# Feed-forward activation transposes moved from TensorE to VectorE 32×32 squares, with pairwise buffers, new semaphores and a new plan

A Trainium2 kernel in raw Bass, reviewed for correctness before it was run.

## The reference

~~~python
import math
import jax, jax.numpy as jnp
from jax import lax
import numpy as np
D_MODEL = 1024
BATCH = 1
SEQ = 256
DEPTH = 2
N_MIXERS = 2
MIX_WIDTH = 2 * D_MODEL
EPS = 1e-6
MEM_LEN = 256
MEM_HEADS = 4
MEM_WIDTH = MIX_WIDTH // 4
MEM_HEAD_DIM = MEM_WIDTH // MEM_HEADS
SSD_HEAD_DIM = 64
SSD_INNER = MIX_WIDTH - MEM_WIDTH
SSD_HEADS = SSD_INNER // SSD_HEAD_DIM
SSD_GROUPS = 4
SSD_HEADS_PER_GROUP = SSD_HEADS // SSD_GROUPS
SSD_STATE = 128
SSD_CONV = 4
SSD_CHUNK = 128
SSD_CONV_DIM = SSD_INNER + 2 * SSD_GROUPS * SSD_STATE
SSD_IN = SSD_INNER + SSD_CONV_DIM + SSD_HEADS + MEM_WIDTH
SB_HEAD_DIM = 128
SB_WIDTH = MIX_WIDTH - MEM_WIDTH
SB_HEADS = SB_WIDTH // SB_HEAD_DIM
SB_BLOCK = 128
SB_IN = 3 * SB_WIDTH + MEM_WIDTH
FFN_HIDDEN = ((-(-8 * D_MODEL // 3) + 255) // 256) * 256
N_SSD_LAYERS = (DEPTH + 1) // 2
N_SB_LAYERS = DEPTH // 2
kernel_name = "hybrid_ssd_stickbreak_memxattn_trunk"
def _rmsnorm(x, g):
    xf = x.astype(jnp.float32)
    y = xf * lax.rsqrt(jnp.mean(xf * xf, axis=-1, keepdims=True) + EPS)
    return (y * g.astype(jnp.float32)).astype(x.dtype)
def _swiglu(h, w_gate_up, w_down):
    g, u = jnp.split(h @ w_gate_up, 2, axis=-1)
    return (jax.nn.silu(g) * u) @ w_down
def _memory_attention(q, mem_n, w_kv, q_g, k_g):
    b, s = q.shape[:2]
    m = mem_n.shape[1]
    q = _rmsnorm(q.reshape(b, s, MEM_HEADS, MEM_HEAD_DIM), q_g)
    k, v = jnp.split(mem_n @ w_kv, 2, axis=-1)
    k = _rmsnorm(k.reshape(b, m, MEM_HEADS, MEM_HEAD_DIM), k_g)
    v = v.reshape(b, m, MEM_HEADS, MEM_HEAD_DIM)
    scores = jnp.einsum("bshd,bmhd->bhsm", q, k).astype(jnp.float32) * (MEM_HEAD_DIM ** -0.5)
    p = jax.nn.softmax(scores, axis=-1).astype(v.dtype)
    o = jnp.einsum("bhsm,bmhd->bshd", p, v)
    return o.reshape(b, s, MEM_WIDTH)
def _causal_depthwise_conv(u, w, bias):
    c = u.shape[-1]
    out = lax.conv_general_dilated(
        u, w[:, None, :].astype(u.dtype), window_strides=(1,),
        padding=[(SSD_CONV - 1, 0)], dimension_numbers=("NWC", "WIO", "NWC"),
        feature_group_count=c)
    return out + bias
def _ssd_chunked(xs, dt, a, bm, cm):
    b, s = xs.shape[:2]
    nc = s // SSD_CHUNK
    L, G, R, P, N = SSD_CHUNK, SSD_GROUPS, SSD_HEADS_PER_GROUP, SSD_HEAD_DIM, SSD_STATE
    f32 = jnp.float32
    xdt = (xs.astype(f32) * dt[..., None]).reshape(b, nc, L, G, R, P)
    da = (dt * a).reshape(b, nc, L, G, R)
    bm = bm.astype(f32).reshape(b, nc, L, G, N)
    cm = cm.astype(f32).reshape(b, nc, L, G, N)
    cs = jnp.cumsum(da, axis=2)
    causal = jnp.tril(jnp.ones((L, L), dtype=bool))[:, :, None, None]
    seg = jnp.where(causal, cs[:, :, :, None] - cs[:, :, None, :], -jnp.inf)
    w_intra = jnp.einsum("bclgn,bcsgn->bclsg", cm, bm)[..., None] * jnp.exp(seg)
    y_diag = jnp.einsum("bclsgr,bcsgrp->bclgrp", w_intra, xdt)
    decay_to_end = jnp.exp(cs[:, :, -1:] - cs)
    chunk_states = jnp.einsum("bclgn,bclgr,bclgrp->bcgrpn", bm, decay_to_end, xdt)
    chunk_decay = jnp.exp(cs[:, :, -1])
    def step(state, inp):
        st, dec = inp
        return state * dec[..., None, None] + st, state
    h0 = jnp.zeros((b, G, R, P, N), f32)
    _, h_in = lax.scan(step, h0, (jnp.moveaxis(chunk_states, 1, 0), jnp.moveaxis(chunk_decay, 1, 0)))
    h_in = jnp.moveaxis(h_in, 0, 1)
    y_off = jnp.einsum("bclgn,bcgrpn->bclgrp", cm, h_in) * jnp.exp(cs)[..., None]
    return (y_diag + y_off).reshape(b, s, SSD_HEADS, P)
def _ssd_mix(h, mem_n, w_in, conv_w, conv_b, dt_bias, a_log, d_skip, norm_g, w_out,
             mem_w_kv, mq_g, mk_g):
    b, s, _ = h.shape
    proj = h @ w_in
    z, xbc, dt_raw, q_mem = jnp.split(
        proj, [SSD_INNER, SSD_INNER + SSD_CONV_DIM, SSD_INNER + SSD_CONV_DIM + SSD_HEADS], axis=-1)
    xbc = jax.nn.silu(_causal_depthwise_conv(xbc, conv_w, conv_b))
    xs, bm, cm = jnp.split(xbc, [SSD_INNER, SSD_INNER + SSD_GROUPS * SSD_STATE], axis=-1)
    dt = jax.nn.softplus(dt_raw.astype(jnp.float32) + dt_bias.astype(jnp.float32))
    a = -jnp.exp(a_log.astype(jnp.float32))
    xs = xs.reshape(b, s, SSD_HEADS, SSD_HEAD_DIM)
    y = _ssd_chunked(xs, dt, a,
                     bm.reshape(b, s, SSD_GROUPS, SSD_STATE),
                     cm.reshape(b, s, SSD_GROUPS, SSD_STATE))
    y = y + d_skip.astype(jnp.float32)[:, None] * xs.astype(jnp.float32)
    y = y.reshape(b, s, SSD_INNER) * jax.nn.silu(z.astype(jnp.float32))
    gs = SSD_INNER // SSD_GROUPS
    y = _rmsnorm(y.reshape(b, s, SSD_GROUPS, gs), norm_g.reshape(SSD_GROUPS, gs))
    y = y.reshape(b, s, SSD_INNER).astype(h.dtype)
    o_mem = _memory_attention(q_mem, mem_n, mem_w_kv, mq_g, mk_g)
    return jnp.concatenate([y, o_mem], axis=-1) @ w_out
def _stick_breaking(q, k, v):
    seq = q.shape[1]
    scale = SB_HEAD_DIM ** -0.5
    outs = []
    for blk in range(seq // SB_BLOCK):
        t0 = blk * SB_BLOCK
        end = t0 + SB_BLOCK
        qb, kb, vb = q[:, t0:end], k[:, :end], v[:, :end]
        z = jnp.einsum("bthd,bshd->bhts", qb, kb).astype(jnp.float32) * scale
        causal = jnp.arange(end)[None, :] < jnp.arange(t0, end)[:, None]
        log_1m = jnp.where(causal, jax.nn.log_sigmoid(-z), 0.0)
        log_survive = lax.cumsum(log_1m, axis=3, reverse=True) - log_1m
        w = jnp.where(causal, jnp.exp(jax.nn.log_sigmoid(z) + log_survive), 0.0)
        outs.append(jnp.einsum("bhts,bshd->bthd", w.astype(vb.dtype), vb))
    return jnp.concatenate(outs, axis=1)
def _sb_mix(h, mem_n, w_in, q_g, k_g, w_out, mem_w_kv, mq_g, mk_g):
    b, s, _ = h.shape
    q, k, v, q_mem = jnp.split(h @ w_in, [SB_WIDTH, 2 * SB_WIDTH, 3 * SB_WIDTH], axis=-1)
    shp = (b, s, SB_HEADS, SB_HEAD_DIM)
    q = _rmsnorm(q.reshape(shp), q_g)
    k = _rmsnorm(k.reshape(shp), k_g)
    o = _stick_breaking(q, k, v.reshape(shp)).reshape(b, s, SB_WIDTH)
    o_mem = _memory_attention(q_mem, mem_n, mem_w_kv, mq_g, mk_g)
    return jnp.concatenate([o, o_mem], axis=-1) @ w_out
def setup_inputs(seed: int = 0) -> dict:
    key = jax.random.key(seed)
    ks = jax.random.split(key, 24)
    nrm = jax.random.normal
    res_scale = 1.0 / math.sqrt(2 * DEPTH)
    dt = jnp.exp(jax.random.uniform(ks[10], (N_SSD_LAYERS, SSD_HEADS))
                 * (math.log(0.1) - math.log(0.001)) + math.log(0.001))
    return {
        "x": nrm(ks[0], (BATCH, SEQ, D_MODEL), jnp.float32),
        "mem": nrm(ks[1], (BATCH, MEM_LEN, D_MODEL), jnp.float32),
        "mix_norm_g": 1.0 + 0.02 * nrm(ks[2], (DEPTH, D_MODEL)),
        "ffn_norm_g": 1.0 + 0.02 * nrm(ks[3], (DEPTH, D_MODEL)),
        "mem_norm_g": 1.0 + 0.02 * nrm(ks[4], (D_MODEL,)),
        "mem_w_kv": nrm(ks[5], (DEPTH, D_MODEL, 2 * MEM_WIDTH)) * D_MODEL ** -0.5,
        "mem_q_norm_g": 1.0 + 0.02 * nrm(ks[6], (DEPTH, MEM_HEAD_DIM)),
        "mem_k_norm_g": 1.0 + 0.02 * nrm(ks[7], (DEPTH, MEM_HEAD_DIM)),
        "ssd_w_in": nrm(ks[8], (N_SSD_LAYERS, D_MODEL, SSD_IN)) * D_MODEL ** -0.5,
        "ssd_conv_w": nrm(ks[9], (N_SSD_LAYERS, SSD_CONV, SSD_CONV_DIM)) * SSD_CONV ** -0.5,
        "ssd_conv_b": 0.02 * nrm(ks[11], (N_SSD_LAYERS, SSD_CONV_DIM)),
        "ssd_dt_bias": dt + jnp.log(-jnp.expm1(-dt)),
        "ssd_a_log": jnp.log(jax.random.uniform(ks[12], (N_SSD_LAYERS, SSD_HEADS), minval=1.0, maxval=16.0)),
        "ssd_d": 1.0 + 0.02 * nrm(ks[13], (N_SSD_LAYERS, SSD_HEADS)),
        "ssd_norm_g": 1.0 + 0.02 * nrm(ks[14], (N_SSD_LAYERS, SSD_INNER)),
        "ssd_w_out": nrm(ks[15], (N_SSD_LAYERS, MIX_WIDTH, D_MODEL)) * MIX_WIDTH ** -0.5 * res_scale,
        "sb_w_in": nrm(ks[16], (N_SB_LAYERS, D_MODEL, SB_IN)) * D_MODEL ** -0.5,
        "sb_q_norm_g": 1.0 + 0.02 * nrm(ks[17], (N_SB_LAYERS, SB_HEAD_DIM)),
        "sb_k_norm_g": 1.0 + 0.02 * nrm(ks[18], (N_SB_LAYERS, SB_HEAD_DIM)),
        "sb_w_out": nrm(ks[19], (N_SB_LAYERS, MIX_WIDTH, D_MODEL)) * MIX_WIDTH ** -0.5 * res_scale,
        "ffn_w_gate_up": nrm(ks[20], (DEPTH, D_MODEL, 2 * FFN_HIDDEN)) * D_MODEL ** -0.5,
        "ffn_w_down": nrm(ks[21], (DEPTH, FFN_HIDDEN, D_MODEL)) * FFN_HIDDEN ** -0.5 * res_scale,
    }
def reference(x, mem, mix_norm_g, ffn_norm_g, mem_norm_g, mem_w_kv, mem_q_norm_g, mem_k_norm_g,
              ssd_w_in, ssd_conv_w, ssd_conv_b, ssd_dt_bias, ssd_a_log, ssd_d, ssd_norm_g, ssd_w_out,
              sb_w_in, sb_q_norm_g, sb_k_norm_g, sb_w_out, ffn_w_gate_up, ffn_w_down):
    mem_n = _rmsnorm(mem, mem_norm_g)
    for i in range(DEPTH):
        j = i // N_MIXERS
        h = _rmsnorm(x, mix_norm_g[i])
        if i % N_MIXERS == 0:
            mix = _ssd_mix(h, mem_n, ssd_w_in[j], ssd_conv_w[j], ssd_conv_b[j], ssd_dt_bias[j],
                           ssd_a_log[j], ssd_d[j], ssd_norm_g[j], ssd_w_out[j],
                           mem_w_kv[i], mem_q_norm_g[i], mem_k_norm_g[i])
        else:
            mix = _sb_mix(h, mem_n, sb_w_in[j], sb_q_norm_g[j], sb_k_norm_g[j], sb_w_out[j],
                          mem_w_kv[i], mem_q_norm_g[i], mem_k_norm_g[i])
        x = x + mix
        x = x + _swiglu(_rmsnorm(x, ffn_norm_g[i]), ffn_w_gate_up[i], ffn_w_down[i])
    return x
_drawn_inputs = setup_inputs
def setup_inputs(seed=0):
    import zlib
    import numpy as np
    out = dict(_drawn_inputs(seed))
    spreads = {}
    factors = {'mix_norm_g': 3.895,
     'ffn_norm_g': 5.524,
     'mem_norm_g': 8.0,
     'mem_q_norm_g': 8.0,
     'mem_k_norm_g': 8.0,
     'ssd_conv_b': 4.892,
     'ssd_d': 180.96,
     'ssd_norm_g': 6.254,
     'sb_q_norm_g': 93.487,
     'sb_k_norm_g': 35.147}
    for name, (base, spread) in spreads.items():
        noise = np.random.default_rng([zlib.crc32(name.encode()), seed]).standard_normal(out[name].shape)
        drawn = base * np.exp(spread * noise) if base else spread * noise
        out[name] = __import__('jax').numpy.asarray(drawn.astype(out[name].dtype))
    for name, factor in factors.items():
        out[name] = (out[name] * factor).astype(out[name].dtype)
    return out
~~~

## The kernel before

This version passed the check below.

Parts that the change does not touch are left out, as marked.

~~~python
from contextlib import ExitStack
import concourse.bass as bass
from concourse import mybir
P = 128
SEQ, D, MEM = 256, 1024, 256
TOK = SEQ // P
KT = D // P
MIX = 2 * D
MEM_W = MIX // 4
MEM_HEADS = 4
INNER = MIX - MEM_W
GROUPS, STATE, HP = 4, 128, 64
HEADS = INNER // HP
HPG = HEADS // GROUPS
GW = INNER // GROUPS
CONV = 4
CONV_DIM = INNER + 2 * GROUPS * STATE
SB_HEADS = INNER // P
FFN = ((-(-8 * D // 3) + 255) // 256) * 256
EPS = 1e-6
FT = CONV_DIM // P
MT = MIX // P
HT = FFN // P
SCALE = float(P) ** -0.5
RING = 4
COLS = 512
UNIT_KT = 4
QM0 = INNER + CONV_DIM
DTQ = (HEADS + MEM_W) // 2
XB = INNER
IN0 = [("B", XB + INNER, COLS), ("dtq0", QM0, DTQ), ("dtq1", QM0 + DTQ, DTQ),
       ("C", XB + INNER + COLS, COLS),
       ("xs0", XB, COLS), ("xs1", XB + COLS, COLS), ("xs2", XB + 2 * COLS, COLS),
       ("km0", 0, COLS), ("vm0", MEM_W, COLS), ("km1", 0, COLS), ("vm1", MEM_W, COLS),
       ("z0", 0, COLS), ("z1", COLS, COLS), ("z2", 2 * COLS, COLS)]
IN1 = [("qm1", 3 * INNER, COLS)] + [(f"k{j}", INNER + j * COLS, COLS) for j in range(3)] + \
      [b for j in range(3) for b in ((f"q{j}", j * COLS, COLS), (f"v{j}", 2 * INNER + j * COLS, COLS))]
FFN_BLOCKS = FFN // 256
OUT0_ROWS = [12, 0, 14, 2, 4, 6, 8, 10]
OUT1_ROWS = [12, 14, 0, 2, 4, 6, 8, 10]
DOWN_ROWS = list(range(0, HT, 2))
U_IN0 = 0
U_OUT0 = U_IN0 + 2 * len(IN0)
U_FFN0 = U_OUT0 + len(OUT0_ROWS)
U_DOWN0 = U_FFN0 + 2 * FFN_BLOCKS
U_IN1 = U_DOWN0 + len(DOWN_ROWS)
U_OUT1 = U_IN1 + 2 * len(IN1)
U_FFN1 = U_OUT1 + len(OUT1_ROWS)
U_DOWN1 = U_FFN1 + 2 * FFN_BLOCKS
UNITS = U_DOWN1 + len(DOWN_ROWS)
U_SEG = 17
A_IN0 = 0
A_OUT0 = A_IN0 + len(IN0)
A_FFN0 = A_OUT0 + 2
A_DOWN0 = A_FFN0 + FFN_BLOCKS
A_IN1 = A_DOWN0 + 2
A_OUT1 = A_IN1 + len(IN1)
A_FFN1 = A_OUT1 + 2
A_DOWN1 = A_FFN1 + FFN_BLOCKS
GC = [(g, c) for g in range(GROUPS) for c in range(TOK)]
HEAD_NORMS = ["qm0", "km0", "km1", "qm1", "k0", "k1", "k2", "q0", "q1", "q2"]
PLAN = {u: [] for u in range(-1, UNITS)}
def _plan():
# ... lines 64 to 74 left out
    at(1, ("par", 1))
    at(4, ("dt",))
    at(6, ("cs",))
    at(7, ("hT", "qm0", 0), ("hT", "qm0", 1))
    at(8, ("memsq",))
    at(12, ("memnorm",))
    at(8, ("csT",))
    for i, u in enumerate((2, 8, 10, 12, 14)):
        for h in range(2):
            at(u + (h if i else 3 * h), ("xb", i, h))
            if i >= 3:
                continue
            at((u if i else 6) + h + 1, ("silu", i, h))
        if i == 0:
            at(7, ("memT", 0, 0), ("memT", 0, 1))
# ... lines 90 to 95 left out
        if i >= 3:
            at(u + 1, ("xsn", i - 3, 0), ("xsn", i - 3, 1), ("silu", i, 0))
            if i == 3:
                at(u + 2, ("silu", i, 1))
    at(16, ("silu", 4, 1))
    at(17, ("xsn", 2, 0), ("xsn", 2, 1))
    at(17, ("hT", "km0", 0), ("hT", "km0", 1))
    for i in range(len(GC) + 2):
        if 1 <= i <= len(GC):
            at(U_SEG + i, ("seg", *GC[i - 1]), ("segm", *GC[i - 1]))
        if i >= 2:
            g, c = GC[i - 2]
            at(U_SEG + i, ("yd", g, c))
            at(U_SEG + i, ("yo", g) if c else ("st", g))
    def memory_attention(l, u_scores, u_p, u_o):
        for u, (hp, t) in zip(u_scores, [(0, 0), (0, 1), (1, 0), (1, 1)]):
            at(u, ("sc", l, hp, t))
            at(u + 1, ("pn", l, hp, t))
        for hp in range(2):
            at(u_p[2 * hp], ("pT", l, 2 * hp))
            at(u_p[2 * hp + 1], ("pT", l, 2 * hp + 1))
            at(u_o[hp], ("mo", l, hp))
        for steps in PLAN.values():
            if ("mo", l, 0) in steps and ("pT", l, 2) in steps:
                assert steps.index(("mo", l, 0)) < steps.index(("pT", l, 2))
    memory_attention(0, (21, 22, 23, 24), (23, 24, 26, 27), (26, 28))
    at(25, ("gate", 0))
    at(27, ("yT", 0), ("yT", 1), ("gate", 1))
    at(28, ("yT", 2))
    at(29, ("hT", "km1", 0), ("hT", "km1", 1))
    at(31, *[("yT", j) for j in range(3, 6)])
    input_transposes(U_FFN0 - 1, 1)
    for l, u in ((0, U_FFN0), (1, U_FFN1)):
        for j in range(FFN_BLOCKS):
            at(u + 2 * j + 2, ("ffnT", l, j))
    input_transposes(U_IN1 - 1, 2)
    u = block_end("v0") + 1
    pairs = SB_HEADS // 2
    for i in range(pairs + 1):
        if i < pairs:
            at(u + 2 * i, ("z", 2 * i), ("z", 2 * i + 1))
            at(u + 2 * i + 1, ("zd", 2 * i), ("zd", 2 * i + 1))
        if i > 0:
            b = 2 * i - 1
            at(u + 2 * i, ("sps", b), ("C", b - 1), ("C", b))
            at(u + 2 * i + 1, ("O", b - 1), ("O", b))
    for n in ("qm1", "k0", "k1", "k2", "q0", "q1", "q2"):
        at(block_end(n) + 2, ("hT", n, 0), ("hT", n, 1))
    k = block_end("qm1") + 4
    memory_attention(1, (k, k + 2, k + 2, k + 4), (k + 5, k + 5, k + 8, k + 8), (k + 6, k + 12))
    for n in HEAD_NORMS:
        at(block_end("dtq1" if n == "qm0" else n) + 1, ("hn", n))
    input_transposes(U_FFN1 - 1, 3)
_plan()
NO_BANK = ("gate", "silu", "seg", "segm", "pn", "dt", "memsq", "memnorm", "sps", "zd", "hn")
EARLY, MIDDLE = ("seg", "pn", "zd", "sps", "hn"), ("segm",)
USES = {s: i for i, s in enumerate(s for u in sorted(PLAN) for s in PLAN[u] if s[0] not in NO_BANK)}
NAT = {"B": ("xb", 0, 1), "qm0": ("hT", "qm0", 1), "C": ("xb", 1, 1), "xs0": ("xb", 2, 1),
       "xs1": ("xb", 3, 1), "xs2": ("xb", 4, 1), "km0": ("hT", "km0", 1), "km1": ("hT", "km1", 1)}
NAT.update({n: ("hT", n, 1) for n in ("qm1", "k0", "k1", "k2", "q0", "q1", "q2")})
NAT_ORDER = list(NAT)
assert HEAD_NORMS == [n for n in NAT_ORDER if n[0] in "kq"]
CONV_TILES = [12, 16, 0, 4, 8]
def trunk(nc, x, mem, mix_norm_g, ffn_norm_g, mem_norm_g, mem_w_kv, mem_q_norm_g, mem_k_norm_g,
          ssd_w_in, ssd_conv_w, ssd_conv_b, ssd_dt_bias, ssd_a_log, ssd_d, ssd_norm_g, ssd_w_out,
          sb_w_in, sb_q_norm_g, sb_k_norm_g, sb_w_out, ffn_w_gate_up, ffn_w_down, out):
    F, R, I32 = mybir.dt.float32, mybir.dt.float32r, mybir.dt.int32
    ACT, ALU, AX = mybir.ActivationFunctionType, mybir.AluOpType, mybir.AxisListType
    ctx = ExitStack()
    with ctx:
        def sb(name, shape, dt=F):
            return ctx.enter_context(nc.sbuf_tensor(name, shape, dt))
        def under(specs):
            guards = [nc.sbuf_tensor(*s) for s in specs]
# ... lines 170 to 173 left out
        UW = UNIT_KT * COLS
        raw = under([(f"raw{i}", [P, UW], F) for i in range(RING)])
        lo = [sb(f"lo{i}", [P, UW], R) for i in range(RING)]
        hi = [sb(f"hi{i}", [P, UW], R) for i in range(RING)]
# ... lines 178 to 190 left out
        ROWS_A, ROWS_B = 80 + 20 + 8, 16 + 12 + 6
# ... lines 192 to 198 left out
            taken[0] += n
            return small[:, taken[0] - n:taken[0]]
        bias_b, alog_b, d_b = cols(HEADS), cols(HEADS), cols(HEADS)
        dtv, dta, dt = cols(2 * HEADS), cols(2 * HEADS), cols(2 * HEADS)
        da, cs, ecs, dte = cols(2 * HEADS), cols(2 * HEADS), cols(HEADS), cols(HEADS)
        ssq_x, rstd_x = cols(2), [cols(2) for _ in range(5)]
        ssq8, r8, v8, h8, t8 = cols(8), cols(8), cols(8), cols(8), cols(8)
        ssqy, ry = cols(8), cols(8)
        mx, sums, rsum = cols(4), cols(8), cols(2)
        gq_scaled = cols(1)
        sp_parts = under([("sp_hi", [P, 2, 384], R), ("sp_lo", [P, 2, 384], R)])
        abuf, spb, lsb, oT_hi1, oT_lo1, qT, kT, vn = under(
            [("abuf", [P, 2, 384], F), ("spb", [P, 2, 384], F), ("lsb", [P, 4, 384], F),
             ("oT_hi1", [P, MT, SEQ], R), ("oT_lo1", [P, MT, SEQ], R),
             ("qT", [P, SB_HEADS, SEQ], F), ("kT", [P, SB_HEADS, SEQ], F), ("vn", [P, 2, INNER], F)])
        uT_hi, uT_lo, sg, un = under(
            [("uT_hi", [P, HT, SEQ], R), ("uT_lo", [P, HT, SEQ], R),
             ("sg", [P, 2, TOK, 256], F), ("un", [P, 2, TOK, 256], F)])
        bcT, xsT, bn, gm, xpad, xdte, seg = under(
            [("bcT", [P, 8, SEQ], F), ("xsT", [P, 4, SEQ], F), ("bn", [P, 4, P], F),
             ("gm", [P, GROUPS, 2, P], F), ("xpad", [P, 2, HPG, P], F), ("xdte", [P, GW], F),
             ("seg", [P, 2, HPG, P], F)])
        oT_hi0 = sb("oT_hi0", [P, MT, SEQ], R)
        oT_lo0 = sb("oT_lo0", [P, MT, SEQ], R)
        y = sb("y", [P, TOK, INNER])
        zs = sb("zs", [P, TOK, INNER])
        conv = [zs[:, i, D:D + 512].rearrange("p (q t) -> p q t", q=2) for i in range(2)]
        p0, pT0 = under([("p0", [P, 2 * TOK, 2, MEM], F), ("pT0", [P, 2, 2, SEQ], F)])
        mT_hi = sb("mT_hi", [P, KT, SEQ], R)
        mT_lo = sb("mT_lo", [P, KT, SEQ], R)
        qmT0 = sb("qmT0", [P, MEM_HEADS, SEQ])
        state = sb("state", [P, GW])
        yoff = sb("yoff", [P, GW])
        segs = [seg[:, 0], seg[:, 1], hg2[:].rearrange("p a k t -> p (a k) t")[:, 0:HPG, :]]
        memn = zs[:, :, 0:D]
        oT_hi, oT_lo = (oT_hi0, oT_hi1), (oT_lo0, oT_lo1)
# ... lines 235 to 240 left out
        acc = [[ctx.enter_context(nc.psum_tensor(f"acc{i}{j}", [P, COLS], F)) for j in range(2)]
               for i in range(2)]
        bank = [ctx.enter_context(nc.psum_tensor(f"bank{i}", [P, COLS], F)) for i in range(4)]
        cs_rows = nc.dram_tensor("cs_rows", (TOK * GROUPS, HPG * P), F, kind="Internal").ap()
        sems = {}
        def S(name):
            if name not in sems:
                sems[name] = ctx.enter_context(nc.semaphore(name))
# ... lines 249 to 255 left out
        def col_unit(w, c0, width, half):
            rows = w[half * UNIT_KT * P:(half + 1) * UNIT_KT * P, c0:c0 + width]
            return rows.rearrange("(t p) n -> p t n", p=P)
        def gate_up_unit(l, j, half):
            return [col_unit(ffn_w_gate_up[l], g * FFN + j * 256, 256, half) for g in range(2)]
        def row_unit(w, kt):
            return w[kt * P:(kt + 2) * P, :].rearrange("(t p) n -> p t n", p=P)
        SRC = []
# ... lines 264 to 266 left out
        SRC += [(row_unit(ssd_w_out[0], kt), UW) for kt in OUT0_ROWS]
        SRC += [(gate_up_unit(0, j, h), UW) for j in range(FFN_BLOCKS) for h in range(2)]
        SRC += [(row_unit(ffn_w_down[0], kt), UW) for kt in DOWN_ROWS]
        SRC += [(col_unit(sb_w_in[0], c0, w_, h), UNIT_KT * w_) for _, c0, w_ in IN1 for h in range(2)]
        SRC += [(row_unit(sb_w_out[0], kt), UW) for kt in OUT1_ROWS]
        SRC += [(gate_up_unit(1, j, h), UW) for j in range(FFN_BLOCKS) for h in range(2)]
        SRC += [(row_unit(ffn_w_down[1], kt), UW) for kt in DOWN_ROWS]
        LANDED = []
        for u, (src, _) in enumerate(SRC):
            LANDED.append((LANDED[u - RING] if u >= RING else 0) + 16 * (2 if isinstance(src, list) else 1))
        PIECES = [2 if u < 2 else 1 for u in range(UNITS)]
        def split_count(u, piece):
            return sum(PIECES[:u]) + piece + 1
        def piece_cols(u, piece):
            n = SRC[u][1] // PIECES[u]
            return slice(piece * n, (piece + 1) * n)
        def wait_landed(eng, u, piece):
            if piece == 0:
# ... lines 285 to 287 left out
        ENDS = {}
# ... lines 289 to 308 left out
        ROWS_AT = [A_OUT0, A_DOWN0, A_OUT1, A_DOWN1]
        MODE = {}
# ... lines 311 to 331 left out
        BLOCK_ACC = {n: A_IN0 + i for i, (n, _, _) in enumerate(IN0)}
# ... lines 333 to 346 left out
        MIX_G = ROWS_A + ROWS_B
        XT_GAIN = [MIX_G, ROWS_A, MIX_G + KT, ROWS_A + KT, 100]
        NORM_G = ROWS_A + 16
        MQ, MK, SQ_, SK_ = ROWS_A + 28, ROWS_A + 30, ROWS_A + 32, ROWS_A + 33
# ... lines 351 to 358 left out
        SC_ORDER = [(l, hp, t) for l in range(2) for hp in range(2) for t in range(TOK)]
# ... lines 360 to 471 left out
        def _(act):
# ... lines 473 to 578 left out
            def steps(step):
# ... lines 580 to 606 left out
                elif kind == "xb":
                    conv_first(step[1], step[2])
                elif kind == "silu":
                    conv_silu(step[1], step[2])
                elif kind == "xsn":
# ... lines 612 to 614 left out
                elif kind == "Bn":
                    wait_full(act, step)
                    read(step, f(bn[:].rearrange("p g n -> p (g n)"), T(step)[:]))
                elif kind == "segm":
                    i = 2 * step[1] + step[2]
                    act.wait_ge(S("seg_diff"), i + 1)
                    s = segs[i % 3].rearrange("p h l -> p (h l)")
                    f(s, s, ACT.Exp).then_inc(S("seg_exp"), 1)
                elif kind == "st":
# ... lines 624 to 627 left out
                    read(step, f(state[:], T(step)[:, 0:GW]))
                elif kind == "gate":
                    half = step[1]
                    if half == 0:
# ... lines 632 to 648 left out
                elif kind == "sc":
                    _, l, hp, t = step
                    i = SC_ORDER.index((l, hp, t))
                    if l == 1 and hp == t == 0:
                        act.preload_act_table_set("natural_log_exp_and_others")
                    act.wait_ge(S("score_max"), i + 1)
# ... lines 655 to 659 left out
                            link(last)
                    read(step, last)
                elif kind == "pT":
                    _, l, h = step
                    wait_full(act, step)
                    if h >= 2:
                        wait_full(act, ("mo", l, 0))
                    elif l == 1:
                        wait_full(act, ("sc", 1, 1, 1))
                    read(step, f(pmT[l][:, h % 2].rearrange("p m t -> p (m t)"), T(step)[:]))
                elif kind == "mo":
                    _, l, hp = step
                    wait_full(act, step)
                    f(oT_hi[l][:, 12 + 2 * hp:14 + 2 * hp, :].rearrange("p h t -> p (h t)"),
                      T(step)[:]).then_inc(S("mo_hi"), 1)
                elif kind == "ffnT":
                    _, l, j = step
                    wait_full(act, step)
                    f(uT_hi[:, 2 * j:2 * j + 2, :].rearrange("p k t -> p (k t)"), T(step)[:]).then_inc(S("uT_hi"), 1)
                elif kind == "z":
                    if step[1] % 2 == 0:
                        return
                    pair = (step[1] - 1, step[1])
                    for h in pair:
                        wait_full(act, ("z", h))
                        if h >= 2:
                            wait_full(act, ("C", step[1] - 2))
                        last = f(abuf[:, h % 2], T(("z", h))[:, 0:384], ACT.Abs)
                    link(last)
                    for h in pair:
                        last = f(abuf[:, h % 2], abuf[:, h % 2], ACT.Exp, scale=-1.0)
# ... lines 691 to 693 left out
                elif kind == "C":
                    b = weights(step[1])
                    wait_read(act, step)
                    f(b, b, ACT.Exp).then_inc(S("w_exp"), 1)
                elif kind == "sps":
                    act.wait_ge(S("sp_masked"), step[1] + 1)
                    f(sp_parts[0][:], spb[:]).then_inc(S("sp_hi"), 1)
# ... lines 701 to 703 left out
            for u in range(-1, UNITS):
                if u == -1 or u in ENDS and ENDS[u][0] == "rows":
                    if u == UNITS - 1:
                        break
                    if u == -1:
                        first_inputs()
                    else:
                        for t in range(TOK):
                            split_to(u + 2 + t)
                            for step in PLAN[u]:
                                if step[0] == "xT" and step[2] == t:
                                    steps(step)
                        split_to(u + 4)
# ... lines 717 to 735 left out
                if u in ENDS:
# ... lines 737 to 739 left out
                    elif kind == "ffn":
# ... lines 741 to 743 left out
                        for t in range(TOK):
                            wait_acc(act, u, t)
                            f(sg[:, j % 2, t, :], acc[a % 2][t][:, 0:256], ACT.Silu,
                              scale=rstd_x[2 * l + 1][:, t:t + 1]).then_inc(S("gate_silu"), 1)
                for step in PLAN[u]:
                    if step[0] not in EARLY + MIDDLE:
# ... lines 750 to 757 left out
        def _(dve):
# ... lines 759 to 765 left out
            def split_piece(w, piece):
                c = piece_cols(w, piece)
                dve.wait_ge(hi_ready, split_count(w, piece))
                v.tensor_tensor(lo[w % RING][:, c], raw[w % RING][:, c],
                                hi[w % RING][:, c].bitcast(F), ALU.subtract).then_inc(lo_ready, 1)
            def split_to(u):
                while split_at[0] < min(u, UNITS):
# ... lines 773 to 827 left out
            def steps(step):
# ... lines 829 to 854 left out
                elif kind == "cs":
# ... lines 856 to 858 left out
                    dve.wait_ge(S("cs_exp"), 2)
                    v.tensor_tensor(dte, dte, dt[:, 0:HEADS], ALU.mult).then_inc(S("dtdte"), 1)
                elif kind == "xb":
                    _, i, h = step
# ... lines 863 to 883 left out
                elif kind == "seg":
# ... lines 885 to 887 left out
                    for h in range(HPG):
                        last = v.tensor_scalar(segs[i % 3][:, h, :], segs[i % 3][:, h, :],
                                               cs[:, heads_of(c, g, 1, h)], 0.0, ALU.subtract, ALU.min)
                    last.then_inc(S("seg_diff"), 1)
                elif kind == "segm":
                    _, g, c = step
                    i = 2 * g + c
# ... lines 895 to 911 left out
                elif kind == "hT":
                    pass
                elif kind == "gate":
                    half = step[1]
                    if half == 0:
# ... lines 917 to 919 left out
                    for g in (2 * half, 2 * half + 1):
                        s = slice(g * GW, (g + 1) * GW)
                        v.tensor_tensor(y[:, :, s], y[:, :, s], zs[:, :, s], ALU.mult).then_inc(S("gated"), 1)
                    dve.wait_ge(S("y_ssq"), TOK * 2 * (half + 1))
# ... lines 924 to 928 left out
                elif kind == "yT":
                    j = step[1]
                    dve.wait_ge(S("yT_hi"), j + 1)
                    for q in range(2):
                        g = NORM_G + 2 * j + q
                        last = v.scalar_tensor_tensor(oT_lo0[:, 2 * j + q, :], T(step)[:, q * SEQ:(q + 1) * SEQ],
                                                      vcol[:, g:g + 1], oT_hi0[:, 2 * j + q, :].bitcast(F),
                                                      ALU.mult, ALU.subtract)
                    read(step, last)
                elif kind == "sc":
# ... lines 939 to 946 left out
                    dve.wait_ge(S("score_max"), i + 1)
                elif kind == "pn":
                    _, l, hp, t = step
                    i = SC_ORDER.index((l, hp, t))
                    wait_read(dve, ("sc",) + step[1:])
                    k = 4 * t + 2 * hp
                    link(v.reciprocal(rsum, sums[:, k:k + 2]))
                    pv = pm[l][2 * hp + t]
                    v.tensor_tensor(pv, pv, each(rsum, MEM), ALU.mult).then_inc(S("p_normed"), 1)
                    dve.wait_ge(S("p_normed"), i + 1)
                elif kind == "mo":
                    _, l, hp = step
                    dve.wait_ge(S("mo_hi"), 2 * l + hp + 1)
                    s = slice(12 + 2 * hp, 14 + 2 * hp)
                    read(step, v.tensor_tensor(oT_lo[l][:, s, :].rearrange("p h t -> p (h t)"), T(step)[:],
                                               oT_hi[l][:, s, :].bitcast(F).rearrange("p h t -> p (h t)"),
                                               ALU.subtract))
                elif kind == "ffnT":
                    _, l, j = step
                    dve.wait_ge(S("uT_hi"), FFN_BLOCKS * l + j + 1)
                    s = slice(2 * j, 2 * j + 2)
                    read(step, v.tensor_tensor(uT_lo[:, s, :].rearrange("p k t -> p (k t)"), T(step)[:],
                                               uT_hi[:, s, :].bitcast(F).rearrange("p k t -> p (k t)"),
                                               ALU.subtract))
                elif kind == "zd":
                    h = step[1]
                    step = ("z", h)
                    l1, ps = abuf[:, h % 2], T(step)[:, 0:384]
                    dve.wait_ge(S("log1p"), h + 1)
                    if h >= 2:
                        wait_full(dve, ("C", h // 2 * 2 - 1))
                    if h >= 4:
                        wait_full(dve, ("O", h - 4))
                    link(v.scalar_tensor_tensor(lsb[:, h % 4], ps, 0.0, l1, ALU.min, ALU.subtract))
                    read(step, v.scalar_tensor_tensor(spb[:, h % 2], ps, 0.0, l1, ALU.max, ALU.add))
                elif kind == "C":
# ... lines 983 to 985 left out
                    read(step, v.tensor_tensor(w, w, T(step)[:, 0:2 * n].rearrange("p (h t) -> p h t", t=n),
                                               ALU.subtract))
                elif kind == "hn":
                    head_norm(step[1])
                elif kind == "sps":
                    dve.wait_ge(S("sp_hi"), step[1] // 2 + 1)
                    v.tensor_tensor(sp_parts[1][:], spb[:], sp_parts[0][:].bitcast(F),
                                    ALU.subtract).then_inc(S("sp_lo"), 1)
                elif kind == "O":
                    h = step[1]
                    dve.wait_ge(S("O_hi"), h + 1)
                    read(step, v.tensor_tensor(oT_lo1[:, h, :], T(step)[:, 0:SEQ],
                                               oT_hi1[:, h, :].bitcast(F), ALU.subtract))
            def head_norm(name):
                i = HEAD_NORMS.index(name)
# ... lines 1001 to 1005 left out
            for u in range(-1, UNITS):
                if u == -1:
# ... lines 1008 to 1010 left out
                    continue
                if u in ENDS and ENDS[u][0] == "rows":
                    i = ENDS[u][2] + 1
                    split_to(u + 2)
                    for t in range(TOK):
                        for h in range(2):
                            wait_acc(dve, u, 2 * t + h)
                            xs_ = xr[:, t, h * COLS:(h + 1) * COLS]
                            v.tensor_tensor(xs_, acc[(ENDS[u][1] + t) % 2][h][:], xs_,
                                            ALU.add).then_inc(S("x_added"), 1)
                        split_to(u + 2 + t)
# ... lines 1022 to 1025 left out
                        row_norm(i, i + 2)
                    continue
                for step in PLAN[u]:
                    if step[0] in EARLY:
                        steps(step)
                split_to(u + (4 if u == 1 else 3))
                for step in PLAN[u]:
                    if step[0] in MIDDLE:
                        steps(step)
                if u in ENDS:
                    kind, a = ENDS[u][:2]
                    name = ENDS[u][2]
                    if kind == "ffn":
                        l, j = ENDS[u][2:]
                        n = FFN_BLOCKS * l + j
                        if j >= 2:
                            wait_full(dve, ("ffnT", l, j - 2))
                        for t in range(TOK):
                            dve.wait_ge(S("gate_silu"), TOK * n + t + 1)
                            v.scalar_tensor_tensor(un[:, j % 2, t, :], acc[a % 2][t][:, 256:512],
                                                   rstd_x[2 * l + 1][:, t:t + 1], sg[:, j % 2, t, :],
                                                   ALU.mult, ALU.mult).then_inc(acc_free[a % 2], 1)
                for step in PLAN[u]:
                    if step[0] not in EARLY + MIDDLE:
                        steps(step)
        @block.tensor
        def _(pe):
            mm = nc.tensor.matmul
            def begin(step):
                i = USES[step]
                if i >= 4:
                    pe.wait_ge(bank_read[i % 4], i // 4)
                return bank[i % 4]
            def tr(dst, src):
                return nc.tensor.transpose(dst, src, ident[:])
            def products(ps, stat_hi, stat_lo, mov_hi, mov_lo, first, last):
# ... lines 1062 to 1073 left out
            def col_products(u, a, half, t, width, act_hi, act_lo, ks=range(UNIT_KT)):
                s = u % RING
                if half == 0 and ks[0] == 0:
                    wait_acc_free(a, t)
                per = UNIT_KT // PIECES[u]
                for k in ks:
                    if k % per == 0:
                        pe.wait_ge(lo_ready, split_count(u, k // per))
                    kt = half * UNIT_KT + k
                    tt, w = slice(t * P, (t + 1) * P), slice(k * width, (k + 1) * width)
                    last = products(acc[a % 2][t][:, 0:width], act_hi[:, kt, tt], act_lo[:, kt, tt],
                                    hi[s][:, w], lo[s][:, w], kt == 0, kt == KT - 1)
                return last
            def row_products(u, a, kt0, t, first, final, act_hi, act_lo):
                s = u % RING
                pe.wait_ge(lo_ready, split_count(u, 0))
                for h in range(2):
                    if first:
                        wait_acc_free(a + t, h)
                    for k in range(2):
                        tt, w = slice(t * P, (t + 1) * P), slice(k * D + h * COLS, k * D + (h + 1) * COLS)
                        last = products(acc[(a + t) % 2][h][:], act_hi[:, kt0 + k, tt], act_lo[:, kt0 + k, tt],
                                        hi[s][:, w], lo[s][:, w], first and k == 0, final and k == 1)
                    if final and (t, h) != (1, 1):
                        last.then_inc(acc_done, 1)
                return last
            def steps(step):
                kind = step[0]
                if kind in NO_BANK:
                    return
                b = begin(step)
                if kind == "par" and step[1] == 0:
                    pe.wait_ge(S("gain_landed"), 16)
                    pe.wait_ge(S("masks"), 4)
# ... lines 1108 to 1140 left out
                elif kind == "xb":
# ... lines 1142 to 1144 left out
                    for q in range(2):
                        for t in range(TOK):
                            c0 = (2 * h + q) * P
                            last = tr(b[:, q * SEQ + t * P:q * SEQ + (t + 1) * P], natb(name)[:, t, c0:c0 + P])
                elif kind == "Bn":
                    pe.wait_ge(S("conv_silu"), 2)
                    for g in range(GROUPS):
                        last = tr(b[:, g * P:(g + 1) * P], bcT[:, g, 0:P])
                elif kind == "xsn":
                    _, j, t = step
                    pe.wait_ge(S("conv_silu"), 2 * (j + 2) + 2)
                    for q in range(4):
                        last = tr(b[:, q * P:(q + 1) * P], xsT[:, q, t * P:(t + 1) * P])
                elif kind == "G":
                    pe.wait_ge(S("conv_silu"), 4)
# ... lines 1160 to 1183 left out
                elif kind == "yT":
                    j = step[1]
                    pe.wait_ge(S("y_normed"), TOK * (j // 3 + 1))
                    for q in range(2):
                        for t in range(TOK):
                            c0 = (2 * j + q) * P
                            last = tr(b[:, q * SEQ + t * P:q * SEQ + (t + 1) * P], y[:, t, c0:c0 + P])
                elif kind == "sc":
                    _, l, hp, t = step
# ... lines 1193 to 1199 left out
                elif kind == "pT":
                    _, l, h = step
                    pe.wait_ge(S("p_normed"), 4 * l + 2 * (h // 2) + 2)
                    for m in range(2):
                        for t in range(TOK):
                            last = tr(b[:, m * SEQ + t * P:m * SEQ + (t + 1) * P],
                                      pm[l][2 * (h // 2) + t][:, h % 2, m * P:(m + 1) * P])
                elif kind == "mo":
                    _, l, hp = step
                    wait_acc_read_all(BLOCK_ACC[f"vm{l}"])
                    for h in range(2):
                        wait_read(pe, ("pT", l, 2 * hp + h))
                    for h in range(2):
                        c0 = (2 * hp + h) * P
                        for m in range(2):
                            last = mm(b[:, h * SEQ:(h + 1) * SEQ], vm[l][:, m, c0:c0 + P], pmT[l][:, h, m, :],
                                      start=(m == 0), stop=(m == 1))
                elif kind == "ffnT":
                    _, l, j = step
                    wait_acc_read_all((A_FFN0, A_FFN1)[l] + j)
                    for q in range(2):
                        for t in range(TOK):
                            last = tr(b[:, q * SEQ + t * P:q * SEQ + (t + 1) * P], un[:, j % 2, t, q * P:(q + 1) * P])
                elif kind == "z":
                    h = step[1]
                    for n in ("k", "q"):
                        wait_read(pe, ("hT", f"{n}{h // 4}", h % 4 // 2))
                    mm(b[:, 0:SEQ], kT[:, h, 0:P], qT[:, h, :], start=True, stop=True)
                    last = mm(b[:, SEQ:SEQ + P], kT[:, h, P:SEQ], qT[:, h, P:SEQ], start=True, stop=True)
                elif kind == "C":
                    h = step[1]
                    pe.wait_ge(S("sp_lo"), h // 2 + 1)
                    if h == 0:
                        pe.wait_ge(S("masks"), 6)
                    n = SEQ if h % 2 == 0 else P
                    c = slice(0, SEQ) if h % 2 == 0 else slice(SEQ, SEQ + P)
                    sums_ = b[:, 0:2 * n].rearrange("p (h t) -> p h t", t=n)
                    for i, part in enumerate(sp_parts):
                        last = mm(sums_, tgt_r[:], part[:, :, c], start=(i == 0), stop=(h % 2 == 1 and i == 1))
                    if h % 2 == 0:
                        for i, part in enumerate(sp_parts):
# ... lines 1241 to 1272 left out
            def column_phase(u0, a0, p, widths, memory=()):
                for i, width in enumerate(widths):
# ... lines 1275 to 1279 left out
                    if i == 0:
# ... lines 1281 to 1288 left out
                            steps(step)
                        col_products(u + 1, a, 1, 1, width, *operand).then_inc(unit_used, 1)
                        for step in PLAN[u + 1]:
                            steps(step)
                        continue
                    if memory and i == min(memory):
                        for t in range(TOK):
                            inputs_ready(4, t)
                    for half in range(2):
                        last = col_products(u + half, a, half, 0, width, *operand)
                        if half == 1:
                            last.then_inc(acc_done, 1)
                        col_products(u + half, a, half, 1, width, *operand).then_inc(unit_used, 1)
                        for step in PLAN[u + half]:
                            steps(step)
            def row_phase(u0, a0, p, rows, needs, act_hi, act_lo):
                def part(i, t):
                    return row_products(u0 + i, a0, rows[i], t, i == 0, i == len(rows) - 1, act_hi, act_lo)
                n = len(rows)
                for i in range(n - 2):
                    for step in needs(rows[i]):
                        wait_read(pe, step)
                    part(i, 0)
                    part(i, 1).then_inc(unit_used, 1)
                    for step in PLAN[u0 + i]:
                        steps(step)
                for i in (n - 2, n - 1):
                    for step in needs(rows[i]):
                        wait_read(pe, step)
                    part(i, 0)
                part(n - 2, 1).then_inc(unit_used, 1)
                for h in range(2 if p else 0):
                    steps(("xT", p, 0, h))
                part(n - 1, 1).then_inc(unit_used, 1)
            def keep_warm(n):
                for _ in range(n):
                    mm(acc[1][0][:, 0:P], ones[:], ones[:], start=True, stop=True)
            pe.wait_ge(S("ones_made"), 1)
            keep_warm(7)
            steps(("par", 0))
            steps(("xT", 0, 0, 0))
            keep_warm(6)
            steps(("xT", 0, 1, 0))
            keep_warm(4)
            column_phase(U_IN0, A_IN0, 0, [b[2] for b in IN0], [i for i, b in enumerate(IN0) if b[0][1:2] == "m"])
            row_phase(U_OUT0, A_OUT0, 1, OUT0_ROWS,
                      lambda kt: [("mo", 0, (kt - 12) // 2)] if kt >= 12 else [("yT", kt // 2)], oT_hi0, oT_lo0)
            column_phase(U_FFN0, A_FFN0, 1, [COLS] * FFN_BLOCKS)
            row_phase(U_DOWN0, A_DOWN0, 2, DOWN_ROWS, lambda kt: [("ffnT", 0, kt // 2)], uT_hi, uT_lo)
            column_phase(U_IN1, A_IN1, 2, [b[2] for b in IN1])
            row_phase(U_OUT1, A_OUT1, 3, OUT1_ROWS,
                      lambda kt: [("mo", 1, (kt - 12) // 2)] if kt >= 12 else [("O", kt), ("O", kt + 1)],
                      oT_hi1, oT_lo1)
            column_phase(U_FFN1, A_FFN1, 3, [COLS] * FFN_BLOCKS)
            row_phase(U_DOWN1, A_DOWN1, None, DOWN_ROWS, lambda kt: [("ffnT", 1, kt // 2)], uT_hi, uT_lo)
_INS = ["x", "mem", "mix_norm_g", "ffn_norm_g", "mem_norm_g", "mem_w_kv", "mem_q_norm_g", "mem_k_norm_g",
        "ssd_w_in", "ssd_conv_w", "ssd_conv_b", "ssd_dt_bias", "ssd_a_log", "ssd_d", "ssd_norm_g", "ssd_w_out",
        "sb_w_in", "sb_q_norm_g", "sb_k_norm_g", "sb_w_out", "ffn_w_gate_up", "ffn_w_down"]
def kernel(**inputs):
# ... lines 1348 to 1352 left out
    for name in _INS:
        a = np.ascontiguousarray(inputs[name])
        arrays[f"in_{name}"] = a
        args.append(nc.dram_tensor(f"in_{name}", a.shape, mybir.dt.from_np(a.dtype), kind="ExternalInput").ap())
    out = nc.dram_tensor("out", (1, SEQ, D), mybir.dt.float32, kind="ExternalOutput").ap()
# ... lines 1358 to 1360 left out
~~~

## The change

The change takes most of the SwiGLU activation transposes off TensorE and out of the PSUM banks. Ten of the eleven hidden blocks per layer are handled in pairs: VectorE transposes 32×32 squares from `un` into a new SBUF buffer `uT`, one output quadrant per weight unit. ScalarE then rounds `uT` into `uT_hi`, and VectorE forms `uT_lo`. The odd last block keeps the `ffnT` path, and the down projection waits on a pair counter instead of a bank counter.

~~~diff
--- before.py
+++ after.py
@@ -35,8 +35,9 @@
        ("z0", 0, COLS), ("z1", COLS, COLS), ("z2", 2 * COLS, COLS)]
 IN1 = [("qm1", 3 * INNER, COLS)] + [(f"k{j}", INNER + j * COLS, COLS) for j in range(3)] + \
       [b for j in range(3) for b in ((f"q{j}", j * COLS, COLS), (f"v{j}", 2 * INNER + j * COLS, COLS))]
 FFN_BLOCKS = FFN // 256
+FFN_PAIRS = FFN_BLOCKS // 2
 OUT0_ROWS = [12, 0, 14, 2, 4, 6, 8, 10]
 OUT1_ROWS = [12, 14, 0, 2, 4, 6, 8, 10]
 DOWN_ROWS = list(range(0, HT, 2))
 U_IN0 = 0
@@ -125,9 +126,13 @@
     at(29, ("hT", "km1", 0), ("hT", "km1", 1))
     at(31, *[("yT", j) for j in range(3, 6)])
     input_transposes(U_FFN0 - 1, 1)
     for l, u in ((0, U_FFN0), (1, U_FFN1)):
-        for j in range(FFN_BLOCKS):
+        for p in range(FFN_PAIRS):
+            for b in range(4):
+                at(u + 4 * p + 4 + b, ("tq", l, p, b))
+            at(u + 4 * p + 7, ("ts", l, p))
+        for j in range(2 * FFN_PAIRS, FFN_BLOCKS):
             at(u + 2 * j + 2, ("ffnT", l, j))
     input_transposes(U_IN1 - 1, 2)
     u = block_end("v0") + 1
     pairs = SB_HEADS // 2
@@ -146,9 +151,9 @@
     for n in HEAD_NORMS:
         at(block_end("dtq1" if n == "qm0" else n) + 1, ("hn", n))
     input_transposes(U_FFN1 - 1, 3)
 _plan()
-NO_BANK = ("gate", "silu", "seg", "segm", "pn", "dt", "memsq", "memnorm", "sps", "zd", "hn")
+NO_BANK = ("gate", "silu", "seg", "segm", "pn", "dt", "memsq", "memnorm", "sps", "zd", "hn", "tq", "ts")
 EARLY, MIDDLE = ("seg", "pn", "zd", "sps", "hn"), ("segm",)
 USES = {s: i for i, s in enumerate(s for u in sorted(PLAN) for s in PLAN[u] if s[0] not in NO_BANK)}
 NAT = {"B": ("xb", 0, 1), "qm0": ("hT", "qm0", 1), "C": ("xb", 1, 1), "xs0": ("xb", 2, 1),
        "xs1": ("xb", 3, 1), "xs2": ("xb", 4, 1), "km0": ("hT", "km0", 1), "km1": ("hT", "km1", 1)}
@@ -210,11 +215,11 @@
         abuf, spb, lsb, oT_hi1, oT_lo1, qT, kT, vn = under(
             [("abuf", [P, 2, 384], F), ("spb", [P, 2, 384], F), ("lsb", [P, 4, 384], F),
              ("oT_hi1", [P, MT, SEQ], R), ("oT_lo1", [P, MT, SEQ], R),
              ("qT", [P, SB_HEADS, SEQ], F), ("kT", [P, SB_HEADS, SEQ], F), ("vn", [P, 2, INNER], F)])
-        uT_hi, uT_lo, sg, un = under(
+        uT_hi, uT_lo, sg, un, uT = under(
             [("uT_hi", [P, HT, SEQ], R), ("uT_lo", [P, HT, SEQ], R),
-             ("sg", [P, 2, TOK, 256], F), ("un", [P, 2, TOK, 256], F)])
+             ("sg", [P, 2, TOK, 256], F), ("un", [P, 4, 2, TOK, P], F), ("uT", [P, 2, 2, TOK, P], F)])
         bcT, xsT, bn, gm, xpad, xdte, seg = under(
             [("bcT", [P, 8, SEQ], F), ("xsT", [P, 4, SEQ], F), ("bn", [P, 4, P], F),
              ("gm", [P, GROUPS, 2, P], F), ("xpad", [P, 2, HPG, P], F), ("xdte", [P, GW], F),
              ("seg", [P, 2, HPG, P], F)])
@@ -671,8 +676,15 @@
                     _, l, hp = step
                     wait_full(act, step)
                     f(oT_hi[l][:, 12 + 2 * hp:14 + 2 * hp, :].rearrange("p h t -> p (h t)"),
                       T(step)[:]).then_inc(S("mo_hi"), 1)
+                elif kind == "ts":
+                    _, l, p = step
+                    n = FFN_PAIRS * l + p
+                    act.wait_ge(S("u_squares"), 4 * n + 4)
+                    for i in range(2):
+                        f(uT_hi[:, 4 * p + 2 * i:4 * p + 2 * i + 2, :].rearrange("p k t -> p (k t)"),
+                          uT[:, i].rearrange("p q t n -> p (q t n)")).then_inc(S("pair_hi"), 1)
                 elif kind == "ffnT":
                     _, l, j = step
                     wait_full(act, step)
                     f(uT_hi[:, 2 * j:2 * j + 2, :].rearrange("p k t -> p (k t)"), T(step)[:]).then_inc(S("uT_hi"), 1)
@@ -960,11 +972,35 @@
                     s = slice(12 + 2 * hp, 14 + 2 * hp)
                     read(step, v.tensor_tensor(oT_lo[l][:, s, :].rearrange("p h t -> p (h t)"), T(step)[:],
                                                oT_hi[l][:, s, :].bitcast(F).rearrange("p h t -> p (h t)"),
                                                ALU.subtract))
+                elif kind == "tq":
+                    _, l, p, b = step
+                    n = FFN_PAIRS * l + p
+                    if b == 0:
+                        for j in (2 * p, 2 * p + 1):
+                            wait_acc_read(dve, (A_FFN0, A_FFN1)[l] + j, 1)
+                        if n:
+                            dve.wait_ge(S("pair_lo"), 2 * n)
+                    rows = un[:].rearrange("p j q t n -> p (j q t) n")
+                    cols_ = uT[:].rearrange("p j q t n -> p (j q t) n")
+                    k = 8 * (p % 2)
+                    for a in range(4):
+                        last = v.transpose(cols_[32 * b:32 * b + 32, :, 32 * a:32 * a + 32],
+                                           rows[32 * a:32 * a + 32, k:k + 8, 32 * b:32 * b + 32])
+                    last.then_inc(S("u_squares"), 1)
+                elif kind == "ts":
+                    _, l, p = step
+                    for i in range(2):
+                        dve.wait_ge(S("pair_hi"), 2 * (FFN_PAIRS * l + p) + i + 1)
+                        s = slice(4 * p + 2 * i, 4 * p + 2 * i + 2)
+                        v.tensor_tensor(uT_lo[:, s, :].rearrange("p k t -> p (k t)"),
+                                        uT[:, i].rearrange("p q t n -> p (q t n)"),
+                                        uT_hi[:, s, :].bitcast(F).rearrange("p k t -> p (k t)"),
+                                        ALU.subtract).then_inc(S("pair_lo"), 1)
                 elif kind == "ffnT":
                     _, l, j = step
-                    dve.wait_ge(S("uT_hi"), FFN_BLOCKS * l + j + 1)
+                    dve.wait_ge(S("uT_hi"), (FFN_BLOCKS - 2 * FFN_PAIRS) * l + j - 2 * FFN_PAIRS + 1)
                     s = slice(2 * j, 2 * j + 2)
                     read(step, v.tensor_tensor(uT_lo[:, s, :].rearrange("p k t -> p (k t)"), T(step)[:],
                                                uT_hi[:, s, :].bitcast(F).rearrange("p k t -> p (k t)"),
                                                ALU.subtract))
@@ -1037,14 +1073,19 @@
                     name = ENDS[u][2]
                     if kind == "ffn":
                         l, j = ENDS[u][2:]
                         n = FFN_BLOCKS * l + j
-                        if j >= 2:
-                            wait_full(dve, ("ffnT", l, j - 2))
+                        if j >= 4:
+                            dve.wait_ge(S("u_squares"), 4 * (FFN_PAIRS * l + j // 2 - 1))
+                        elif l:
+                            dve.wait_ge(S("u_squares"), 4 * FFN_PAIRS)
+                            wait_full(dve, ("ffnT", 0, FFN_BLOCKS - 1))
                         for t in range(TOK):
                             dve.wait_ge(S("gate_silu"), TOK * n + t + 1)
-                            v.scalar_tensor_tensor(un[:, j % 2, t, :], acc[a % 2][t][:, 256:512],
-                                                   rstd_x[2 * l + 1][:, t:t + 1], sg[:, j % 2, t, :],
+                            v.scalar_tensor_tensor(un[:, j % 4, :, t, :],
+                                                   acc[a % 2][t][:, 256:512].rearrange("p (q n) -> p q n", q=2),
+                                                   rstd_x[2 * l + 1][:, t:t + 1],
+                                                   sg[:, j % 2, t, :].rearrange("p (q n) -> p q n", q=2),
                                                    ALU.mult, ALU.mult).then_inc(acc_free[a % 2], 1)
                 for step in PLAN[u]:
                     if step[0] not in EARLY + MIDDLE:
                         steps(step)
@@ -1218,9 +1259,9 @@
                     _, l, j = step
                     wait_acc_read_all((A_FFN0, A_FFN1)[l] + j)
                     for q in range(2):
                         for t in range(TOK):
-                            last = tr(b[:, q * SEQ + t * P:q * SEQ + (t + 1) * P], un[:, j % 2, t, q * P:(q + 1) * P])
+                            last = tr(b[:, q * SEQ + t * P:q * SEQ + (t + 1) * P], un[:, j % 4, q, t, :])
                 elif kind == "z":
                     h = step[1]
                     for n in ("k", "q"):
                         wait_read(pe, ("hT", f"{n}{h // 4}", h % 4 // 2))
@@ -1300,22 +1341,27 @@
                             last.then_inc(acc_done, 1)
                         col_products(u + half, a, half, 1, width, *operand).then_inc(unit_used, 1)
                         for step in PLAN[u + half]:
                             steps(step)
+            def wait_rows(step):
+                if step[0] == "ffnT" and step[2] < 2 * FFN_PAIRS:
+                    pe.wait_ge(S("pair_lo"), 2 * FFN_PAIRS * step[1] + step[2] + 1)
+                else:
+                    wait_read(pe, step)
             def row_phase(u0, a0, p, rows, needs, act_hi, act_lo):
                 def part(i, t):
                     return row_products(u0 + i, a0, rows[i], t, i == 0, i == len(rows) - 1, act_hi, act_lo)
                 n = len(rows)
                 for i in range(n - 2):
                     for step in needs(rows[i]):
-                        wait_read(pe, step)
+                        wait_rows(step)
                     part(i, 0)
                     part(i, 1).then_inc(unit_used, 1)
                     for step in PLAN[u0 + i]:
                         steps(step)
                 for i in (n - 2, n - 1):
                     for step in needs(rows[i]):
-                        wait_read(pe, step)
+                        wait_rows(step)
                     part(i, 0)
                 part(n - 2, 1).then_inc(unit_used, 1)
                 for h in range(2 if p else 0):
                     steps(("xT", p, 0, h))
~~~

## The check

The check is the build for the chip, then a run in the instruction-level simulator with its race detector on. The run must end, and the outputs must be finite and agree with the reference within bounds. The ways it can end:

A. it passes
B. a data race: two accesses to the same memory (SBUF, PSUM or DRAM) that nothing orders, a PSUM bank conflict among them
C. a semaphore race: a wait that different increments can meet, or an increment or clear that is not ordered with a wait and can change what the wait sees
D. deadlock or hang: instructions wait on each other for ever, whether the build finds the cycle, the simulator stops, or the run times out
E. NaN or inf turns up in an output or on the way
F. wrong values: finite, but they differ from the reference by more than the check allows
G. a read of memory that was never written or still holds another tile's data, or an access out of bounds
H. the build refuses the kernel: no space, an operand or instruction that the hardware rules do not allow, or a check of the builder such as low-precision accumulation
I. the chip stops the program with an error

## The review, before the run

**Sizes.** FFN is 2816, so `FFN_BLOCKS` is 11, `FFN_PAIRS` is 5, and only j=10 stays on `ffnT`.

**Layout.**
- `un` flattens to 16 rows of 128 and `k = 8 * (p % 2)` selects slots 2(p%2) and 2(p%2)+1. These equal j%4 for j=2p and 2p+1.
- Each transpose puts `un[32a+c, jqt, 32b+r]` at `uT[32b+r, jqt, 32a+c]`. The loops over a and b cover all 16 squares, so no element of `uT` is unwritten.
- `uT[:, i]` flattened as (q t n) matches `uT_hi[:, 4p+2i:4p+2i+2, :]` flattened as (k t).
- The reshaped `scalar_tensor_tensor` operands are all [128, 2, 128].

**`un`.**
- The transposes wait on `wait_acc_read(dve, …+ j, 1)` for both blocks. The writes were issued in earlier units (block 2p+1 ends at offset 4p+3, `tq` starts at 4p+4).
- On reuse, block j≥4 waits for `4 * (FFN_PAIRS * l + j // 2 - 1)`. For j=4 that is one whole pair, the previous owner of slots 0 and 1. For j=10 it is pairs 0–3, and slot 2 belonged to pair 3.
- In layer 1, j<4 waits for 20 squares and for the TensorE read of block 10.

**`uT`.**
- It is single buffered. `tq` b=0 waits `pair_lo >= 2n`.
- Each `pair_lo` follows a `pair_hi` wait, so both the ScalarE and VectorE reads are finished.
- ScalarE waits `4n+4`. Only the fourth transpose of each quadrant increments, which relies on in-order completion, as `seg_diff` already does.

**Counts.**
- `pair_hi` and `pair_lo` rise by 2 per pair. The TensorE wait `2 * FFN_PAIRS * l + j + 1` is exactly block j's increment.
- `uT_hi` now rises once per layer, and the rewritten wait evaluates to l+1.
- Each new counter has one incrementing engine.

**Deadlock.**
- Pair 4 runs at offsets 20–23, the last two being the first down units. TensorE needs pair 4 only at down row 8.
- VectorE's splits at offsets 20–23 need no ring slot later than that of block 10's second unit, which needs nothing of pair 4.
- `ffnT` for j=10 follows down row 0 on TensorE and needs nothing later.
- Within a unit, ScalarE does its Silu before `ts`, and VectorE does `un`, then `tq`, then `ts`. No cycle appears.
- `tq` and `ts` are in `NO_BANK`. `USES` is rebuilt from the plan, so bank numbers follow.

**Overlaid SBUF.**
- The `under` groups appear to share addresses. This group grows from 53,248 to 61,440 bytes per partition, below the roughly 81,920 of the layer-1 group, so space holds.
- By that reconstruction, the added bytes fall on the rest of `zs`, on `p0`/`mT_hi`, and in layer 1 on `qT` and the first heads of `kT`.
- `zs`, `p0` and `mT_hi` are last used before FFN0. TensorE's later accumulations, then `gate_silu`, order those uses before the new writes.
- Going into layer 1, TensorE waits `pair_lo` 10 before finishing the down rows, and `kT` is written only after its later transposes. Going into FFN1, every `z` product precedes the FFN1 accumulations.

**Hardware rules.** The VectorE page of the Trainium skill limits the VectorE transpose to 32×32 blocks, and the code uses exactly that. Each transpose has a single SBUF input, so the two-quadrant hang rule does not apply. Numerics stay hi/lo over an exact fp32 copy.

**Least trusted place.** `v.transpose` with a strided [32, 8, 32] operand and different input and output quadrants comes first. It is right if the instruction works on the stream in groups of 32. The omitted bodies of `wait_acc_read` and `under` come next.

Chances: A 80%, B 5%, C 1%, D 3%, E 1%, F 4%, G 1%, H 4%, I 1%.

Forecast: A

## The result

The version passed the check. It also gave the right result on a Trainium2 chip.

## Why

The version passed, so what follows is the code reasoning that agrees with that result. No run with a wait removed is shown, so every "would break" below is not run.

**The squares cover the block exactly.** The transpose writes `cols_[32 * b:32 * b + 32, :, 32 * a:32 * a + 32]` from `rows[32 * a:32 * a + 32, k:k + 8, 32 * b:32 * b + 32]`. Partition range and free range swap between the two sides, so the four values of `a` and four of `b` give a full 128×128 transpose for each of the eight (j, q, t) rows. Leaving `32 * a` and `32 * b` unswapped on one side would transpose inside the squares but leave the squares themselves in place, giving finite wrong values.

**`un` has four slots, and each reuse waits for its old owner.** `4 * (FFN_PAIRS * l + j // 2 - 1)` is 4 for blocks 4 and 5 of layer 0, which is all of pair 0. It is 8 for 6 and 7, 12 for 8 and 9, and 16 for block 10, whose slot 2 belonged to pair 3.

VectorE waits here on its own counter, so program order matters. Block 4 ends at offset 9 and pair 0's squares sit at offsets 4 to 7. Block 10 ends at offset 21 and pair 3's squares sit at 16 to 19. The increments always come first in the stream. Had the plan put a pair's squares after the block that reuses its slots, VectorE would wait for itself.

At the layer change, slot 2 was last read by TensorE rather than VectorE. The `elif l:` branch therefore also has `wait_full(dve, ("ffnT", 0, FFN_BLOCKS - 1))`.

**`uT` is single buffered.** VectorE's squares come first, ScalarE's rounding waits `4 * n + 4`, and VectorE's subtraction waits for `pair_hi`. The next pair's first squares wait `pair_lo` at `2 * n`. Since each `pair_lo` follows its `pair_hi`, that one wait covers both readers. Without it, VectorE's earlier `pair_hi` waits would still cover ScalarE's reads, but within a layer nothing except program order on VectorE would stand between the last subtraction's read of `uT` and the next pair's first squares' writes.

**The down projection waits on the right block.** `2 * FFN_PAIRS * step[1] + step[2] + 1` is 10l + j + 1, and `pair_lo` rises once per block, in block order. Down unit 8, counted from 0 (`kt` 16), needs block 8, the first of pair 4, whose squares and split lie at offsets 20 to 23. Offsets 22 and 23 are the first two down units, which need only blocks 0 and 1, so no cycle closes.

**The odd block kept its path with a new count.** ScalarE now increments `uT_hi` once per layer, and the rewritten wait comes to l + 1. The old expression, `FFN_BLOCKS * l + j + 1`, would ask for 11 in layer 0 where only 1 ever arrives, and VectorE would hang. `NO_BANK` also had to gain `tq` and `ts`, since `USES` numbers the PSUM banks from every other planned step.

**Space.** By the printed shapes the group grows from 53,248 to 61,440 bytes per partition, against 81,920 for the layer-1 group. If the groups share a base, as the printed shapes suggest, `uT` lies on heads 0 to 3 of `kT`. TensorE passes the last `pair_lo` wait of layer 0 before the layer-1 products and transposes that feed `kT`.

**Not settled.** The bodies of `wait_acc_read`, `wait_full` and `at`, and all but one line of `under`, are left out, so the overlay, the planned offsets and those waits rest on their names and on the pass.

## On a chip

A simulator pass alone leaves open whether the silicon honours Vector-to-Vector order where only program order is relied on, as between the four transposes of a quadrant, of which only the last increments `u_squares`; the Trainium skill's page "VectorE: DVE Perf Modes" measures stale same-engine reads when no semaphore lies between. The same page's model of held instructions covers these four: each of the later three reads from another start quadrant than the one before it, so it starts only when every earlier Vector instruction has finished. If `wait_acc_read` does what its name says, the code puts a semaphore wait between every `un` or `uT` write and its VectorE reader, and the reported Trainium2 run gave the right result. Nothing shown says how often it was run or how much time it saved.

## The review in hindsight

The forecast was right. Two steps decided it. The first worked the slot reuse out by number: "For j=4 that is one whole pair, the previous owner of slots 0 and 1. For j=10 it is pairs 0–3, and slot 2 belonged to pair 3." The second placed pair 4 against the down rows: "TensorE needs pair 4 only at down row 8." Together they closed the likeliest race and the likeliest hang.

The least trusted place was the strided [32, 8, 32] transpose across quadrants. The build, the simulator and the chip all accepted it.

One step was left thin. The `un` paragraph counts the waits for reuse but does not say that VectorE is waiting on its own `u_squares`, where a wrong order would hang it. The offsets in the plan, 4 to 7 for pair 0 against 9 for block 4, show the order is sound; the deadlock paragraph gives the order within a unit and then just "No cycle appears."

## What to carry to other kernels

When work moves from one engine to another, list every counter the old path fed and recompute each wait for the steps that remain; here the odd block's `uT_hi` wait had to be renumbered. Where an engine waits on a counter it increments itself, check that the increment stands earlier in its own stream on every trip, the last pair and the layer change included. When a transpose is built from VectorE's 32×32 blocks, which the Trainium skill's page "VectorE: DVE Perf Modes" gives as its limit, check that partition and free block indices swap between source and destination.
